# A change to a kernel

A Trainium2 kernel in raw Bass. Each change is traced through the code before it is run; then its result is given, and at the end why.

## The inputs

From the reference program:

~~~python
D_MODEL = 1024
BATCH = 1
SEQ = 256
DEPTH = 1
CHUNK = 64
Q_BLOCK = 128
DSA_HEADS = 8
DSA_HEAD_DIM = D_MODEL // DSA_HEADS
IDX_HEADS = 8
IDX_DIM = 64
IDX_TOPK_MAX = 256
GLA_HEADS = 4
GLA_DK = D_MODEL // 2 // GLA_HEADS
GLA_DV = D_MODEL // GLA_HEADS
GATE_RANK = 16
GATE_TAU = 16.0
N_EXPERTS = 32
TOP_K = 4
D_FF = D_MODEL
SWIGLU_LIMIT = 7.0
SWIGLU_ALPHA = 1.702
EXPERT_BLOCK = 128
EPS = 1e-6
IN_SIZES = (DSA_HEADS * DSA_HEAD_DIM, DSA_HEADS * DSA_HEAD_DIM, DSA_HEADS * DSA_HEAD_DIM,
            IDX_HEADS * IDX_DIM, IDX_DIM, IDX_HEADS,
            GLA_HEADS * GLA_DK, GLA_HEADS * GLA_DK, GLA_HEADS * GLA_DV, GLA_HEADS * GLA_DV,
            GATE_RANK, D_MODEL, D_MODEL)
IN_WIDTH = sum(IN_SIZES)
kernel_name = 'hybrid_dsa_gla_moe_adaln_block'
_drawn_inputs = setup_inputs
def setup_inputs(seed: int = 0) -> dict:
    key = jax.random.key(seed)
    ks = jax.random.split(key, 24)
    D = D_MODEL
    def nrm(k, shape, scale):
        return jax.random.normal(k, shape, jnp.float32) * scale
    return {
        'x': nrm(ks[0], (BATCH, SEQ, D), 1.0),
        'c': nrm(ks[1], (BATCH, D), 1.0),
        'w_ada': nrm(ks[2], (DEPTH, D, 6 * D), D ** -0.5),
        'b_ada': nrm(ks[3], (DEPTH, 6 * D), 0.02),
        'norm1_g': 1.0 + nrm(ks[4], (DEPTH, D), 0.02),
        'w_in': nrm(ks[5], (DEPTH, D, IN_WIDTH), D ** -0.5),
        'w_gate_lr': nrm(ks[6], (DEPTH, GATE_RANK, GLA_HEADS * GLA_DK), GATE_RANK ** -0.5),
        'b_gate': nrm(ks[7], (DEPTH, GLA_HEADS * GLA_DK), 0.1),
        'gla_norm_g': 1.0 + nrm(ks[8], (DEPTH, GLA_DV), 0.02),
        'w_branch_a': nrm(ks[9], (DEPTH, DSA_HEADS * DSA_HEAD_DIM, D), (DSA_HEADS * DSA_HEAD_DIM) ** -0.5),
        'w_branch_b': nrm(ks[10], (DEPTH, GLA_HEADS * GLA_DV, D), (GLA_HEADS * GLA_DV) ** -0.5),
        'w_out': nrm(ks[11], (DEPTH, D, D), D ** -0.5),
        'norm2_g': 1.0 + nrm(ks[12], (DEPTH, D), 0.02),
        'router_w': nrm(ks[13], (DEPTH, D, N_EXPERTS), D ** -0.5),
        'router_b': nrm(ks[14], (DEPTH, N_EXPERTS), 0.01),
        'w_gate_up': nrm(ks[15], (DEPTH, N_EXPERTS, D, 2 * D_FF), D ** -0.5),
        'b_gate_up': nrm(ks[16], (DEPTH, N_EXPERTS, 2 * D_FF), 0.02),
        'w_down': nrm(ks[17], (DEPTH, N_EXPERTS, D_FF, D), D_FF ** -0.5),
        'b_down': nrm(ks[18], (DEPTH, N_EXPERTS, D), 0.02),
        'final_g': 1.0 + nrm(ks[19], (D,), 0.02),
    }
def setup_inputs(seed=0):
    import zlib
    import numpy as np
    out = dict(_drawn_inputs(seed))
    spreads = {}
    factors = {'gla_norm_g': 3.889,
     'b_gate_up': 6.732,
     'b_down': 8.0,
     'final_g': 7.897,
     'router_b': 3.764}
    for name, (base, spread) in spreads.items():
        noise = np.random.default_rng([zlib.crc32(name.encode()), seed]).standard_normal(out[name].shape)
        drawn = base * np.exp(spread * noise) if base else spread * noise
        out[name] = __import__('jax').numpy.asarray(drawn.astype(out[name].dtype))
    for name, factor in factors.items():
        out[name] = (out[name] * factor).astype(out[name].dtype)
    return out
~~~

## The kernel

This version passes the check below. Parts that the changes do not touch are left out, as marked.

~~~python
import itertools
import math
from contextlib import ExitStack
import concourse.bass as bass
from concourse import mybir
F32 = mybir.dt.float32
I32 = mybir.dt.int32
BF16 = mybir.dt.bfloat16
ALU = mybir.AluOpType
ACT = mybir.ActivationFunctionType
AX = mybir.AxisListType
ds = bass.ds
P = 128
CHUNK = 64
# ... lines 15 to 17 left out
TOP_K = 4
LIMIT = 7.0
ALPHA = 1.702
GATE_MOST = LIMIT / (1.0 + math.exp(-ALPHA * LIMIT))
HIDDEN = -1.0e30
GONE = -3.0e38
PAD = -2.0e38
SLOTS = 64
PLAN = (
# ... lines 27 to 35 left out
    + [("ya0", "A"), ("ya1", "A"), ("lg4", "V"), ("lg5", "V"), ("gb2", "V"), ("gb3", "V")]
    + [(f"pt{i}", "A") for i in range(2, 6)] + [(f"o{i}", "V") for i in range(4)] + [("ya2", "A"), ("ya3", "A")]
    + [("ga0", "A"), ("ga1", "A"), ("ga2", "A"), ("ga3", "A"), ("ab0", "V")]
    + [(f"yT{i}", "A") for i in range(4)] + [("gm0", "A"), ("gm1", "A"), ("ab1", "V")]
# ... lines 40 to 46 stand in the diff
FIRST = ["ada0", "ada1", "ada2", "colA", "xT0", "xT2", "ada3", "colB", "xT1", "xT3"]
TAKEN = [(name, TAKER[name]) for name in FIRST] + PLAN[10:]
OUT_COUNT = {name: 1 + sum(1 for _, w in TAKEN[:n] if w == who) for n, (name, who) in enumerate(TAKEN)}
PIECES = (
# ... lines 51 to 54 left out
    + [p for r, (kind, c) in enumerate((k, c) for k in ("ga", "gm", "wa", "wb") for c in range(2))
# ... lines 56 to 59 left out
def hybrid_block(nc, x, c, w_ada, b_ada, norm1_g, w_in, w_gate_lr, b_gate, gla_norm_g, w_branch_a, w_branch_b, w_out,
                 norm2_g, router_w, router_b, w_gate_up, b_gate_up, w_down, b_down, final_g, out):
    _, T, D = x.shape
    TT, KT = T // P, D // P
# ... lines 64 to 69 left out
    E = w_gate_up.shape[1]
    MAXB = E + T * TOP_K // SLOTS
# ... lines 72 to 74 left out
    col, at = {}, 0
# ... lines 76 to 84 left out
    with ExitStack() as ctx:
        KB = 1024
        base = 16512
        def sb(name, at_kb, shape, dt=F32):
            return nc.alloc_sbuf_tensor_at(name, shape, dt, offset=base + int(at_kb * KB))
        def sem(name):
            return ctx.enter_context(nc.semaphore(name))
# ... lines 92 to 145 left out
        ident = sb("ident", 194, [P, P])
        ones = sb("ones", 194.5, [P, P])
        inv32 = sb("inv32", 195, [P, P])
        stack = sb("stack", 197.0, [P, 32])
        before = sb("before", 195.5, [P, P])
# ... lines 151 to 155 left out
        def small(name, shape, dt=F32):
            n = 1
            for s in shape[1:]:
                n *= s
            t = sb(name, m_at[0], shape, dt)
            m_at[0] += (n * 4 + 31) // 32 * 32 / KB
            assert base + m_at[0] * KB <= 229368
            return t
# ... lines 164 to 180 left out
        rs = small("rs", [P, 8])
        rt_a = small("rt_a", [P, 8])
        rt_b = small("rt_b", [P, 8])
        lg = sb("lg", 184, [P, TT, E + TOP_K])
# ... lines 185 to 217 stand in the diff
        gt2q = sb("gt2q", 149.75, [P, 512])
        pick = sb("pick", 151.75, [P, TT, SLOTS], BF16)
        part = [sb(f"part{i}", at, [P, TT, D], BF16) for i, at in enumerate((120, 124, 190))]
# ... lines 221 to 223 left out
        xg = sb("xg", 128, [P, 4, P])
        gx = sb("gx", 130, [P, 512])
        gcl = sb("gcl", 132, [P, 512])
        sig = sb("sig", 134, [P, 512])
        act_t = sb("act_t", 138, [P, 512])
        actT = sb("actT", 140, [P, 4, P])
        ysb = sb("ysb", 142, [P, 512])
        sel = sb("sel", 144, [P, TT, SLOTS])
        selw = sb("selw", 144.5, [P, TT, 2, SLOTS])
        selwT = sb("selwT", 145.5, [P, T])
        wT = sb("wT", 147, [P, P])
        esel = sb("esel", 148, [3 * E, SLOTS], BF16)
# ... lines 236 to 239 left out
        bank = [ctx.enter_context(nc.psum_tensor(f"bank{i}", [P, 512], F32)) for i in range(8)]
        sum_bank = [[bank[6], bank[7]], [bank[0], bank[1]]]
        gu_bank = [bank[4], bank[3]]
        x_bank, a_bank = bank[2], bank[5]
        tile_full = sem("tile_full")
        out_act = sem("out_act")
        out_dve = sem("out_dve")
        piece_in = [sem(f"piece_in{i}") for i in range(NP2)]
        x_in, wsm_in, wgl_in, late_in = (sem(n) for n in ("x_in", "wsm_in", "wgl_in", "late_in"))
        param_in, param_full, param_out = (sem(n) for n in ("param_in", "param_full", "param_out"))
        g2_in, fg_in, brow_in = sem("g2_in"), sem("fg_in"), sem("brow_in")
        modq_ready = sem("modq_ready")
        pool_step, dve_step, act_step = sem("pool_step"), sem("dve_step"), sem("act_step")
        consts_ready = sem("consts_ready")
        gain1_ready = sem("gain1_ready")
        csig_ready, silc_ready, xss_ready, xvar_ready, xroot_ready, xn_ready = (
            sem(n) for n in ("csig_ready", "silc_ready", "xss_ready", "xvar_ready", "xroot_ready", "xn_ready"))
        softp_ready, gsum_ready, gexp_ready, gdiff_ready, gdec_ready, kd_ready = (
            sem(n) for n in ("softp_ready", "gsum_ready", "gexp_ready", "gdiff_ready", "gdec_ready", "kd_ready"))
        rel_used, at_masked, s_ready = sem("rel_used"), sem("at_masked"), sem("s_ready")
        nmx_ready, exp_ready, prob_ready, gsig_ready = sem("nmx_ready"), sem("exp_ready"), sem("prob_ready"), sem("gsig_ready")
# ... lines 261 to 267 stand in the diff
        x2_kept, x2_back = sem("x2_kept"), sem("x2_back")
        gu_in = [sem(f"gu_in{j}") for j in range(8)]
        dn_in = [sem(f"dn_in{j}") for j in range(4)]
        bgu_in, bd_in = sem("bgu_in"), sem("bd_in")
        gu_used = [sem(f"gu_used{j}") for j in range(8)]
        dn_used = [sem(f"dn_used{j}") for j in range(3)]
        bias3_ready = sem("bias3_ready")
        part_ready, left_ready, gate_ready, esel_ready, scaled_act, scaled_dve = (sem(n) for n in ("part_ready", "left_ready", "gate_ready", "esel_ready", "scaled_act", "scaled_dve"))
        sel_ready, gath_full, gx_out, gxT_full, xg_out = (
            sem(n) for n in ("sel_ready", "gath_full", "gx_out", "gxT_full", "xg_out"))
        selw_ready, selwT_full, selw_out = sem("selw_ready"), sem("selwT_full"), sem("selw_out")
        gu_full, gcl_ready, ucl_ready, sig_ready, gs_ready, act_ready = (
            sem(n) for n in ("gu_full", "gcl_ready", "ucl_ready", "sig_ready", "gs_ready", "act_ready"))
        actT_full, actT_out, y_full, y_out, sc_full = (
            sem(n) for n in ("actT_full", "actT_out", "y_full", "y_out", "sc_full"))
        numbers_ready, zrow_ready = sem("numbers_ready"), sem("zrow_ready")
        iota_ready, add_done, last_full = sem("iota_ready"), sem("add_done"), sem("last_full")
        fss_ready, fvar_ready, froot_ready, rs_ready, stored = (
            sem(n) for n in ("fss_ready", "fvar_ready", "froot_ready", "rs_ready", "stored"))
        def tile(name):
            return bank[NUMBER[name] % 8]
        def wait_tile(eng, name):
            eng.wait_ge(tile_full, NUMBER[name] + 1)
# ... lines 291 to 295 left out
        def wait_out(eng, name):
            eng.wait_ge(out_act if TAKER[name] == "A" else out_dve, OUT_COUNT[name])
        class Steps:
# ... lines 299 to 305 left out
            def settle(self):
                self.eng.wait_ge(*self.last)
        block = ctx.enter_context(nc.Block())
        @block.sync
        def _(sp):
            def load_expert_piece(e, j):
                if j < 8:
                    w = w_gate_up[0, e, (j // 2) * 2 * P:(j // 2 + 1) * 2 * P, :].rearrange("(p r) n -> p r n", r=2)
                    sp.dma_start(gu_slot[j][:], w[:, j % 2, :]).then_inc(gu_in[j], 16)
                else:
                    i = j - 8
                    w = w_down[0, e, (i // 2) * 4 * P:(i // 2 + 1) * 4 * P, :].rearrange("(p r) n -> p r n", r=4)
                    sp.dma_start(dn_slot[i][:], w[:, 2 * (i % 2):2 * (i % 2) + 2, :]).then_inc(dn_in[i], 16)
            def land(e, n):
                w, rows, r = ((w_gate_up, slice(n * 2 * P, (n + 1) * 2 * P), 2) if n < 4 else
                              (w_down, slice((n - 4) * 4 * P, (n - 3) * 4 * P), 4))
                src = w[0, e, rows, :] if isinstance(e, int) else w[0, ds(e, 1), rows, :].rearrange("a p n -> (a p) n")
                sp.dma_start(landing[n % 3][:].rearrange("p a n -> p (a n)"),
                             src.rearrange("(p r) n -> p (r n)", r=r)).then_inc(unit_landed[n], 16)
            for n, (kind, i, last) in enumerate(PIECES):
                if n >= NP2:
                    wait_read(sp, PIECES[n - NP2][2])
                sp.dma_start(piece[n % NP2][:], piece_source(kind, i)).then_inc(piece_in[n % NP2], 16)
                if n == 3:
                    sp.dma_start(wsm[:, :, 0:96], columns(w_in, col["ki"], 96)).then_inc(wsm_in, 16)
                    sp.dma_start(wsm[:, :, 96:P], columns(w_in, col["lr"], 32)).then_inc(wsm_in, 16)
                if n == 4:
                    sp.dma_start(wgl[:], w_gate_lr[0]).then_inc(wgl_in, 16)
                if n == 7:
                    sp.dma_start(gng[:], gla_norm_g[0:1, :].to_broadcast([P, DV])).then_inc(late_in, 16)
                    sp.dma_start(wr[:], router_w[0].rearrange("(k p) n -> p k n", p=P)).then_inc(late_in, 16)
                    sp.dma_start(rb[:], router_b[0:1, :]).then_inc(late_in, 16)
                if kind in ("wa", "wb"):
                    wait_tile(sp, "o3")
                    load_expert_piece(0, 8 + 2 * (kind == "wb") + i)
            for j in range(8):
                user = [last for n, (_, _, last) in enumerate(PIECES) if n % NP2 == j // 2][-1]
                wait_read(sp, user)
                load_expert_piece(0, j)
            second_unit_in_place = [gu_in[1], gu_in[3], gu_in[5], gu_in[7], dn_in[1], dn_in[3]]
            for t in range(TT):
                sp.wait_ge(x2_ready, 2 * t + 2)
                sp.dma_start(x2_store[t * P:(t + 1) * P, :], xs[:, t, :]).then_inc(x2_kept, 16)
            sp.wait_ge(h2_ready, 4)
            sp.wait_ge(gate_ready, 3)
            land(1, 0)
            sp.wait_ge(x2_kept, 32)
            sp.wait_ge(gath_full, 1)
            sp.wait_ge(part_ready, 3 * TT)
# ... lines 355 to 369 stand in the diff
            sp.wait_ge(second_unit_in_place[4], 16 * E)
            sp.dma_start(xs[:], x2_store.rearrange("(t p) n -> p t n", p=P)).then_inc(x2_back, 16)
            for t in range(TT):
                for q in range(2):
                    cols_ = slice(512 * q, 512 * q + 512)
                    sp.wait_ge(scaled_dve if t else scaled_act, q + 1)
                    sp.dma_start(out[0, t * P:(t + 1) * P, cols_], final[:, t, cols_]).then_inc(stored, 16)
            sp.wait_ge(stored, 32 * TT)
        @block.gpsimd
        def _(pool):
# ... lines 380 to 405 left out
            pool.dma_start(sc2g[:], norm2_g[0:1, :].to_broadcast([P, D])).then_inc(g2_in, 16)
            for part, dst in ((2, gt1), (3, sh2), (5, gt2), (4, fgb)):
                pool.dma_start(dst[:], b_ada[0:1, part * D:(part + 1) * D].to_broadcast([P, D])).then_inc(brow_in, 16)
# ... lines 409 to 414 left out
            step(nc.gpsimd.iota(steps8[:], [[SLOTS, T // SLOTS]], base=0, channel_multiplier=0,
                                allow_small_or_imprecise_dtypes=True))
            step.settle()
            step(nc.gpsimd.memset(steps8[:, 0:1], -1.0))
            for i in range(3):
# ... lines 420 to 426 stand in the diff
            for q in range(2):
                step.settle()
                step(nc.gpsimd.tensor_copy(gt2q[64 * q:64 * q + 64, :], gt2[64 * q:64 * q + 64, 512 * q:512 * q + 512]), gate_ready)
            pool.wait_ge(bd_in, 64)
            step.settle()
            step(nc.gpsimd.tensor_tensor(bd[:], bd[:], gt2[:], ALU.mult), gate_ready)
            pool.wait_ge(tables_ready, 1)
            with pool.Fori(1, E) as e:
                free = pool.value_load(table_used[0:1, ds(e, 1)], min_val=1, max_val=MAXB + 1)
                for j in range(12):
                    place, there, used = ((gu_slot[j][:], gu_in[j], gu_used[j]) if j < 8 else
# ... lines 438 to 440 left out
                    nc.gpsimd.tensor_copy(place, landing[j // 2 % 3][:, j % 2, :]).then_inc(there, 16)
        @block.scalar
        def _(act):
# ... lines 444 to 450 left out
            def take(name, *ops):
                wait_tile(act, name)
                for n, (o, i, f, kw) in enumerate(ops):
                    ins = A(o, i, f, **kw)
                    if n == len(ops) - 1:
                        step(ins, out_act)
                    else:
                        step(ins)
# ... lines 459 to 472 left out
            take("small", (kiT[0:64, :], tile("small")[0:64, 0:T], ACT.Copy, {}),
                 (kiT[64:P, :], tile("small")[0:64, 0:T], ACT.Copy, {}),
                 (wiT[:], tile("small")[64:64 + IH, 0:T], ACT.Copy, dict(scale=float(IH) ** -0.5)),
                 (lrT[:], tile("small")[96:96 + RANK, 0:T], ACT.Copy, {}))
# ... lines 477 to 555 left out
            for i in range(4):
                wait_tile(act, f"o{i}")
                for j in range(2):
                    step(A(ojunk[:], tile(f"o{i}")[:, j * DV:(j + 1) * DV], ACT.Square,
                           accum_out=sq[:, 2 * i + j:2 * i + j + 1]), oss_ready)
# ... lines 561 to 604 left out
            step(A(warm[:, 1:2], ident[:, 0:1], ACT.Exp))
            for t in range(TT):
                act.wait_ge(rneg_ready, t + 1)
                step(A(eexp[:, t, :], lg[:, t, 0:E], ACT.Exp, bias=nr8[:, t:t + 1]), rexp_ready)
            act.wait_ge(gath_full, 1)
# ... lines 610 to 638 stand in the diff
                    act.wait_ge(add_done, 2 * t + q + 1)
                    step.settle()
                    step(A(junk2[:, 0:512], xs[:, t, 512 * q:512 * q + 512], ACT.Square, accum_out=sq[:, 2 * q + t:2 * q + t + 1]),
# ... lines 642 to 649 left out
        def _(dve):
            V = nc.vector
            step = Steps(dve, dve_step)
            def chain(ins, signal=None):
                step(ins, signal)
                step.settle()
            def inverse_root(n, count, seen, var_ready, root_ready, first=0, done=None):
# ... lines 657 to 659 left out
                dve.wait_ge(root_ready, 1 if n > 1 else first + 1)
# ... lines 661 to 714 left out
            for t in range(TT):
                first = 2 * t * CHUNK + CHUNK
# ... lines 717 to 894 left out
            second_norm(1)
            for n, s_ in enumerate(gu_used + dn_used + [y_full]):
                step(V.memset(primer[:, n:n + 1], 0.0), s_)
# ... lines 898 to 903 stand in the diff
                chain(V.tensor_copy(lg[:, t, 0:E], tile(f"rl{t}")[:, 0:E]), out_dve)
                chain(V.max(r8[:, t, :], lg[:, t, 0:E]))
# ... lines 906 to 976 stand in the diff
                dve.wait_ge(selw_ready, g1_)
# ... lines 978 to 994 stand in the diff
                dve.wait_ge(last_full, t + 1)
                for q in range(2):
                    cols_ = slice(512 * q, 512 * q + 512)
                    step(V.tensor_tensor(xs[:, t, cols_], sum_bank[t][q][:], xs[:, t, cols_], ALU.add), add_done)
# ... lines 999 to 1009 left out
        def _(pe):
            M = nc.tensor.matmul
# ... lines 1012 to 1015 left out
            def begin(name):
                assert PLAN[filled[0]][0] == name, (PLAN[filled[0]][0], name)
                if filled[0] >= 8:
                    wait_out(pe, PLAN[filled[0] - 8][0])
                filled[0] += 1
                return tile(name)
            def full(ins):
                ins.then_inc(tile_full, 1)
# ... lines 1024 to 1060 left out
            nc.tensor.transpose(bank[7][:, 0:4 * KT + GH], param_rows[:], ident[0:4 * KT + GH, 0:4 * KT + GH]).then_inc(param_full, 1)
# ... lines 1062 to 1265 left out
            for t in range(TT):
# ... lines 1267 to 1271 left out
                for r in range(2):
                    wait_out(pe, f"hh{2 * t + r}")
                    for q in range(4):
                        k = 4 * r + q
                        ins = M(ps[32 * q:32 * q + 32, 0:P], wr[:, k, :], h2T[:, k, t * P:(t + 1) * P], start=(r == 0), stop=(r == 1))
                full(ins)
                ps = begin(f"rl{t}")
                M(ps[:, 0:E], ones[0:1, :], rb[:], start=True, stop=False)
                wait_out(pe, f"rp{t}")
                full(M(ps[:, 0:E], rpart[:, t * P:(t + 1) * P], stack[:], start=False, stop=True))
# ... lines 1282 to 1296 stand in the diff
                ins.then_inc(gath_full, 1)
            def gather_transposes(into):
                for j in range(4):
                    ins = nc.tensor.transpose(into[:, j * P:(j + 1) * P],
                                              gx[:].rearrange("p (m i r) -> p m r i", m=2, r=2)[:, j // 2, j % 2, :], ident[:])
                ins.then_inc(gxT_full, 1)
# ... lines 1303 to 1324 stand in the diff
                            start=False, stop=last)
                return ins
            def bias_rows():
                for i in range(4):
# ... lines 1329 to 1343 stand in the diff
                        for q in range(2):
                            cols_ = slice(1024 * u + 512 * q, 1024 * u + 512 * q + 512)
                            ins = M(gu_bank[u][64 * q:64 * q + 64, :], xg[:, k % 4, 64 * (k // 4):64 * (k // 4) + 64],
                                    gu_slot[k][:, cols_], start=(k == 0), stop=(k == KT - 1))
                    ins.then_inc(gu_used[k] if k < KT - 1 else gu_full, 1)
                    if k == 0:
                        for u in range(2):
# ... lines 1351 to 1357 stand in the diff
                    for q in range(2):
                        ins = M(x_bank[64 * q:64 * q + 64, :], pick[:, t, :], part[i][:, t, 512 * q:512 * q + 512],
                                start=(t == 0 and i == 0), stop=(t == TT - 1 and i == 2))
# ... lines 1361 to 1366 stand in the diff
                pe.wait_ge(selw_ready, g1_)
                for t in range(TT):
                    ins = nc.tensor.transpose(gu_bank[0][:, t * P:(t + 1) * P], selw[:, t, :, :].rearrange("p a s -> p (a s)"), ident[:])
                ins.then_inc(selwT_full, 1)
                pe.wait_ge(act_ready, g1_)
# ... lines 1372 to 1380 stand in the diff
                        pe.wait_ge(dn_in[f // 2], landed)
                    for q in range(2):
                        ins = M(a_bank[64 * q:64 * q + 64, :], actT[:, f % 4, 64 * (f // 4):64 * (f // 4) + 64],
# ... lines 1384 to 1392 stand in the diff
            scatter(1, last=True).then_inc(last_full, 1)
_INS = ['x', 'c', 'w_ada', 'b_ada', 'norm1_g', 'w_in', 'w_gate_lr', 'b_gate', 'gla_norm_g', 'w_branch_a', 'w_branch_b',
        'w_out', 'norm2_g', 'router_w', 'router_b', 'w_gate_up', 'b_gate_up', 'w_down', 'b_down', 'final_g']
# ... lines 1396 to 1409 left out
~~~

## The check

Each version is built for the chip and then run in the instruction-level simulator with its race detector on. The run must end, and the outputs must be finite and agree with the reference within bounds. A version can fail by a data race, a semaphore race, a deadlock, NaN or inf, wrong values, a read of memory that it has not written, or a refusal by the build. The simulator fills memory that was never written with NaN and refuses most reads of bytes that still belong to an earlier tile.

## Change 1, to the kernel above

~~~diff
--- before.py
+++ after.py
@@ -40,7 +40,7 @@
     + [("gm2", "A"), ("gm3", "A"), ("ab2", "V"), ("wa0", "V"), ("wa1", "V"), ("ab3", "V")]
     + [("wa2", "V"), ("wa3", "V"), ("ab4", "V"), ("wb0", "V"), ("wb1", "V"), ("ab5", "V")]
     + [("wb2", "V"), ("wb3", "V"), ("ab6", "V"), ("wo0", "V"), ("wo2", "V"), ("ab7", "V"), ("wo1", "V"), ("wo3", "V")]
-    + [("hh0", "A"), ("hh1", "A"), ("rp0", "A"), ("rl0", "V"), ("hh2", "A"), ("hh3", "A"), ("rp1", "A"), ("rl1", "V"), ("rt", "V"), ("te", "V"), ("wt", "A")]
+    + [("hh0", "A"), ("hh1", "A"), ("rp0", "A"), ("rl0", "V"), ("hh2", "A"), ("hh3", "A"), ("rp1", "A"), ("rl1", "V"), ("rt", "V"), ("br", "V"), ("te", "V")]
 )
 NUMBER = {name: n for n, (name, _) in enumerate(PLAN)}
 TAKER = dict(PLAN)
@@ -185,33 +185,38 @@
         lgw = sb("lgw", 184.5, [P, TT, E + TOP_K])
         r8 = sb("r8", 185, [P, TT, 8])
         nr8 = sb("nr8", 185.25, [P, TT])
-        chosen = sb("chosen", 185.5, [P, TT, E])
+        chosen = sb("chosen", 189, [P, TT, 3, E])
         eexp = sb("eexp", 185.75, [P, TT, E])
         wts = sb("wts", 186, [P, TT, E])
         wts4 = sb("wts4", 187.5, [P, TT, 2, E])
         slot_id = sb("slot_id", 186.25, [P, TT, E])
         blocks = sb("blocks", 186.5, [P, E])
         blk_t = sb("blk_t", 186.75, [P, E])
-        cum = sb("cum", 187, [P, E])
-        cumx = sb("cumx", 187.25, [P, E])
-        le = sb("le", 187.5, [MAXB + 1, E])
-        eofc = sb("eofc", 187.75, [MAXB + 1, 1])
-        eofw = sb("eofw", 149.25, [MAXB + 1, 3 * E])
         first_slot = small("first_slot", [P, TT])
+        slot0 = small("slot0", [P, TT])
         steps8 = small("steps8", [P, T // SLOTS])
         over = sb("over", 188.25, [P, E, T // SLOTS])
         rpart = sb("rpart", 152, [P, T])
-        eof = small("eof", [1, MAXB + 1])
-        need_w = small("need_w", [1, MAXB + 1])
-        table_e = small("table_e", [1, MAXB + 1], I32)
-        table_w = small("table_w", [1, MAXB + 1], I32)
-        table_used = small("table_used", [1, E], I32)
-        table_n = small("table_n", [1, 1], I32)
-        number = small("number", [P, 1])
+        table = small("table", [1, 2 * (MAXB + 1) + 2 * E + 1], I32)
+        ends = [0, MAXB + 1, 2 * (MAXB + 1), 2 * (MAXB + 1) + E, 2 * (MAXB + 1) + 2 * E, 2 * (MAXB + 1) + 2 * E + 1]
+        table_e, table_w, table_x, table_used, table_n = (table[0:1, a:b] for a, b in zip(ends, ends[1:]))
+        sorts_row = small("sorts_row", [P, E])
+        sorts_col = small("sorts_col", [3 * E, 1])
+        place_of = small("place_of", [3 * E, E])
+        key_row = sb("key_row", 187, [P, E])
+        dump = sb("dump", 188.75, [3 * E, E])
+        over_col = sb("over_col", 187.25, [3 * E, T // SLOTS])
+        by_rank = sb("by_rank", 149.25, [E, E])
+        blocks_w = sb("blocks_w", 132, [E, 3 * E])
+        first_w = sb("first_w", 132.5, [E, P])
+        by_place = sb("by_place", 133, [E, E])
+        started = sb("started", 133.25, [3 * E, MAXB + 1])
+        blocks_col, key_col, rank_col, place_col, place16, first_col, first1, end_col = (
+            sb(n, 149.375 + i / 32, [3 * E, 1]) for i, n in enumerate(
+                ("blocks_col", "key_col", "rank_col", "place_col", "place16", "first_col", "first1", "end_col")))
         expert_no = small("expert_no", [3 * E, 1])
         of_block = small("of_block", [3 * E, MAXB + 1])
         primer = small("primer", [P, 14])
-        usedf = small("usedf", [1, E])
         iota = small("iota", [P, SLOTS])
         warm = small("warm", [P, 2])
         param_rows = sb("param_rows", 144, [4 * KT + GH, P])
@@ -261,7 +266,7 @@
         oss_ready, ovar_ready, oroot_ready, yb_ready = (sem(n) for n in ("oss_ready", "ovar_ready", "oroot_ready", "yb_ready"))
         merged_ready, x2_ready, x2ss_ready, x2var_ready, x2root_ready, h2_ready = (
             sem(n) for n in ("merged_ready", "x2_ready", "x2ss_ready", "x2var_ready", "x2root_ready", "h2_ready"))
-        eofc_ready = sem("eofc_ready")
+        ranks_ready, places_ready, wt_full, wt_out = (sem(n) for n in ("ranks_ready", "places_ready", "wt_full", "wt_out"))
         rneg_ready, rexp_ready, chosen_ready, wts_ready, tables_ready = (
             sem(n) for n in ("rneg_ready", "rexp_ready", "chosen_ready", "wts_ready", "tables_ready"))
         unit_landed = [sem(f"unit_landed{n}") for n in range(6)]
@@ -355,15 +360,20 @@
             sp.wait_ge(left_ready, 2 * TT)
             land(1, 1)
             land(1, 2)
-            def land_rest(e):
+            def expert_at(place):
+                return sp.value_load(table_x[0:1, ds(place, 1)], min_val=0, max_val=E - 1)
+            def land_rest(place):
+                expert = expert_at(place)
                 for n in range(3, 6):
-                    sp.wait_ge(second_unit_in_place[n - 3], 16 * e + 16)
-                    land(e, n)
-            with sp.Fori(1, E - 1) as e:
-                land_rest(e)
+                    sp.wait_ge(second_unit_in_place[n - 3], 16 * place + 16)
+                    land(expert, n)
+            sp.wait_ge(tables_ready, 1)
+            with sp.Fori(1, E - 1) as place:
+                land_rest(place)
+                expert = expert_at(sp.snap(place + 1))
                 for n in range(3):
-                    sp.wait_ge(second_unit_in_place[n + 3], 16 * e + 16)
-                    land(sp.snap(e + 1), n)
+                    sp.wait_ge(second_unit_in_place[n + 3], 16 * place + 16)
+                    land(expert, n)
             land_rest(E - 1)
             sp.wait_ge(second_unit_in_place[3], 16 * E)
             sp.dma_start(fgl[:], final_g.rearrange("(a n) -> a n", a=1).to_broadcast([P, D])).then_inc(fg_in, 16)
@@ -420,7 +430,17 @@
                 step(nc.gpsimd.iota(expert_no[E * i:E * (i + 1), :], [[0, 1]], base=0, channel_multiplier=1,
                                     allow_small_or_imprecise_dtypes=True))
                 step.settle()
-            step(nc.gpsimd.iota(number[:], [[0, 1]], base=0, channel_multiplier=1,
+            step(nc.gpsimd.memset(sorts_row[:], float(SLOTS)))
+            step(nc.gpsimd.memset(sorts_col[:], float(SLOTS)))
+            step.settle()
+            step(nc.gpsimd.memset(sorts_row[:, 0:2], 0.0))
+            for i in range(3):
+                step(nc.gpsimd.memset(sorts_col[E * i:E * i + 2, :], 0.0))
+            for i, first in enumerate((6, 3, 5, 2, 7, 4)):
+                step(nc.gpsimd.iota(place_of[:, 5 * i:5 * i + 5], [[6, 5]], base=first, channel_multiplier=0,
+                                    allow_small_or_imprecise_dtypes=True))
+            step.settle()
+            step(nc.gpsimd.iota(place_of[:, 30:32], [[1, 2]], base=0, channel_multiplier=0,
                                 allow_small_or_imprecise_dtypes=True), numbers_ready)
             wait_out(pool, "ab7")
             pool.wait_ge(bias3_ready, 1)
@@ -610,29 +630,33 @@
             step(A(gx[:], x_bank[:], ACT.Copy), gx_out)
             act.wait_ge(gxT_full, 1)
             step(A(xg[:].rearrange("p j s -> p (j s)"), x_bank[:], ACT.Copy), xg_out)
-            take("wt", (wT[:], tile("wt")[:, 0:P], ACT.Copy, {}))
             act.wait_ge(gate_ready, 3)
             for i in range(3):
                 for t in range(TT):
                     if i > 0:
                         act.wait_ge(left_ready, TT * (i - 1) + t + 1)
                     step(A(part[i][:, t, :], (left if i else h2)[:, t, :], ACT.Copy), part_ready)
+            act.wait_ge(wt_full, 1)
+            A(wT[:], x_bank[:, 0:P], ACT.Copy).then_inc(wt_out, 1)
             act.wait_ge(tables_ready, 1)
-            nb = act.value_load(table_n[0:1, 0:1], min_val=1, max_val=MAXB)
-            with act.Fori(0, nb) as g:
-                g1_ = act.snap(g + 1)
-                g2_ = act.snap(g + 2)
+            nb = act.value_load(table_n, min_val=E, max_val=MAXB)
+            def act_block(g1_, g2_):
                 act.wait_ge(gu_full, g1_)
                 A(sig[:], gu_bank[0][:], ACT.Sigmoid, scale=ALPHA).then_inc(sig_ready, 1)
-                act.wait_ge(gath_full, g2_)
-                A(gx[:], x_bank[:], ACT.Copy).then_inc(gx_out, 1)
+                if g2_ is not None:
+                    act.wait_ge(gath_full, g2_)
+                    A(gx[:], x_bank[:], ACT.Copy).then_inc(gx_out, 1)
                 act.wait_ge(actT_full, g1_)
                 A(actT[:].rearrange("p c s -> p (c s)"), a_bank[:], ACT.Copy).then_inc(actT_out, 1)
-                act.wait_ge(gxT_full, g2_)
-                A(xg[:].rearrange("p j s -> p (j s)"), x_bank[:], ACT.Copy).then_inc(xg_out, 1)
+                if g2_ is not None:
+                    act.wait_ge(gxT_full, g2_)
+                    A(xg[:].rearrange("p j s -> p (j s)"), x_bank[:], ACT.Copy).then_inc(xg_out, 1)
                 act.wait_ge(selwT_full, g1_)
                 act.wait_ge(sc_full, g1_)
                 A(selwT[:], gu_bank[0][:, 0:T], ACT.Copy).then_inc(selw_out, 1)
+            with act.Fori(0, act.snap(nb - 1)) as g:
+                act_block(act.snap(g + 1), act.snap(g + 2))
+            act_block(nb, None)
             step(A(warm[:, 0:1], ident[:, 0:1], ACT.Sqrt))
             for t in range(TT):
                 for q in range(2):
@@ -898,6 +922,8 @@
             step(V.memset(selwT[:], 0.0), selw_out)
             step(V.memset(ysb[:], 0.0), y_out)
             step(V.memset(zrow[:], 0.0), zrow_ready)
+            dve.wait_ge(numbers_ready, 1)
+            step(V.tensor_scalar(esel[:], ones[0:3 * E, 0:SLOTS], expert_no[:], None, ALU.is_gt), esel_ready)
             step(V.memset(lg[:, :, E:E + TOP_K], PAD))
             for t in range(TT):
                 wait_tile(dve, f"rl{t}")
@@ -906,71 +932,96 @@
                 step(V.tensor_scalar(nr8[:, t:t + 1], r8[:, t, 0:1], -1.0, None, ALU.mult), rneg_ready)
                 chain(V.memset(r8[:, t, TOP_K:8], PAD))
                 chain(V.match_replace(lgw[:, t, :], r8[:, t, :], lg[:, t, :], GONE))
-                step(V.tensor_scalar(chosen[:, t, :], lgw[:, t, 0:E], GONE, None, ALU.is_equal), chosen_ready)
+                step(V.tensor_scalar(chosen[:, t, :, :], lgw[:, t:t + 1, 0:E].to_broadcast([P, 3, E]), GONE, None, ALU.is_equal),
+                     chosen_ready)
             wait_tile(dve, "rt")
             for t in range(TT):
-                step(V.scalar_tensor_tensor(first_slot[:, t:t + 1], tile("rt")[:, t * E:t * E + 1], 1.0, chosen[:, t, 0:1],
+                step(V.scalar_tensor_tensor(first_slot[:, t:t + 1], tile("rt")[:, t * E:t * E + 1], 1.0, chosen[:, t, 0, 0:1],
                                             ALU.add, ALU.mult))
             step.settle()
             for t in range(TT):
                 ins = V.tensor_scalar(sel[:, t, :], iota[:], 1.0, first_slot[:, t:t + 1], ALU.add, ALU.is_equal)
             ins.then_inc(sel_ready, 1)
-            counts = tile("rt")[:, TT * E:TT * E + E]
-            dve.wait_ge(numbers_ready, 1)
-            chain(V.tensor_tensor(over[:], counts.unsqueeze(2).to_broadcast([P, E, T // SLOTS]),
-                                  steps8[:].unsqueeze(1).to_broadcast([P, E, T // SLOTS]), ALU.is_gt))
+            counts, counts_col = tile("rt")[:, TT * E:TT * E + E], tile("rt")[0:3 * E, (TT + 1) * E:(TT + 1) * E + 1]
+            chain(V.tensor_tensor(over_col[:], counts_col.to_broadcast([3 * E, T // SLOTS]), steps8[0:3 * E, :], ALU.is_gt))
+            step(V.tensor_tensor(over[:], counts.unsqueeze(2).to_broadcast([P, E, T // SLOTS]),
+                                 steps8[:].unsqueeze(1).to_broadcast([P, E, T // SLOTS]), ALU.is_gt))
+            chain(V.tensor_reduce(blocks_col[:], over_col[:], AX.X, ALU.add))
             chain(V.tensor_reduce(blocks[:], over[:], AX.X, ALU.add))
-            chain(V.tensor_tensor_scan(cum[:], ones[:, 0:E], blocks[:], 0.0, ALU.mult, ALU.add))
-            chain(V.tensor_scalar(le[:], cum[0:MAXB + 1, :], number[0:MAXB + 1, :], None, ALU.is_le))
-            chain(V.tensor_reduce(eofc[:], le[:], AX.X, ALU.add))
-            step(V.tensor_copy(eofw[:], eofc[:].to_broadcast([MAXB + 1, 3 * E])), eofc_ready)
-            chain(V.tensor_tensor(cumx[:], cum[:], blocks[:], ALU.subtract))
-            for t in range(TT):
-                chain(V.scalar_tensor_tensor(slot_id[:, t, :], cumx[:], float(SLOTS), tile("rt")[:, t * E:(t + 1) * E],
-                                             ALU.mult, ALU.add), out_dve if t == 1 else None)
-                chain(V.scalar_tensor_tensor(slot_id[:, t, :], slot_id[:, t, :], 1.0, chosen[:, t, :], ALU.add, ALU.mult))
-                chain(V.tensor_scalar(slot_id[:, t, :], slot_id[:, t, :], -1.0, None, ALU.add))
-            wait_tile(dve, "te")
-            step(V.tensor_scalar(of_block[:], tile("te")[0:3 * E, 0:MAXB + 1], expert_no[:], None, ALU.is_equal))
-            chain(V.tensor_scalar(eof[:], tile("te")[0:1, 0:MAXB + 1], float(E - 1), None, ALU.min), out_dve)
-            step(V.tensor_copy(table_e[:], eof[:]))
-            step(V.tensor_scalar(need_w[:], eof[:], 16.0, 16.0, ALU.mult, ALU.add))
-            chain(V.tensor_scalar(usedf[:], cumx[0:1, :], 1.0, None, ALU.add))
-            step(V.tensor_copy(table_w[:], need_w[:]))
-            step(V.tensor_copy(table_used[:], usedf[:]))
-            chain(V.tensor_copy(table_n[:], cum[0:1, E - 1:E]), tables_ready)
-            step(V.tensor_scalar(esel[:], ones[0:3 * E, 0:SLOTS], of_block[:, 0:1], None, ALU.mult), esel_ready)
+            step(V.scalar_tensor_tensor(key_col[:], blocks_col[:], sorts_col[:], expert_no[:], ALU.mult, ALU.subtract))
+            chain(V.tensor_tensor(key_row[:], blocks[:], sorts_row[:], ALU.mult))
+            chain(V.tensor_tensor(key_row[:], key_row[:], iota[:, 0:E], ALU.subtract))
+            step(V.tensor_scalar(blocks_w[:], ones[0:E, 0:3 * E], blocks_col[0:E, :], None, ALU.mult))
+            chain(V.scalar_tensor_tensor(dump[:], key_row[0:3 * E, :], key_col[:], ones[0:3 * E, 0:E], ALU.is_gt, ALU.mult,
+                                         accum_out=rank_col[:]))
+            step(V.tensor_scalar(by_rank[:], iota[0:E, 0:E], rank_col[0:E, :], None, ALU.is_equal), ranks_ready)
+            chain(V.scalar_tensor_tensor(dump[:], iota[0:3 * E, 0:E], rank_col[:], place_of[:], ALU.is_equal, ALU.mult,
+                                         accum_out=place_col[:]))
+            step(V.tensor_scalar(by_place[:], iota[0:E, 0:E], place_col[0:E, :], None, ALU.is_equal))
+            chain(V.tensor_scalar(place16[:], place_col[:], 16.0, 16.0, ALU.mult, ALU.add))
+            wait_tile(dve, "br")
+            chain(V.scalar_tensor_tensor(dump[:], place_of[:], place_col[:], tile("br")[0:3 * E, 0:E], ALU.is_lt, ALU.mult,
+                                         accum_out=first_col[:]), out_dve)
+            step(V.tensor_scalar(started[:], iota[0:3 * E, 0:MAXB + 1], first_col[:], None, ALU.is_ge))
+            chain(V.tensor_tensor(end_col[:], first_col[:], blocks_col[:], ALU.add))
+            step(V.tensor_scalar(first1[:], first_col[:], 1.0, None, ALU.add))
+            step(V.tensor_scalar(first_w[:], ones[0:E, :], first_col[0:E, :], None, ALU.mult))
+            step.settle()
+            step(V.scalar_tensor_tensor(of_block[:], iota[0:3 * E, 0:MAXB + 1], end_col[:], started[:], ALU.is_lt, ALU.mult),
+                 places_ready)
             for t in range(TT):
                 dve.wait_ge(rexp_ready, t + 1)
                 step.settle()
-                chain(V.scalar_tensor_tensor(wts[:, t, :], eexp[:, t, :], 1.0, chosen[:, t, :], ALU.mult, ALU.mult,
+                chain(V.scalar_tensor_tensor(wts[:, t, :], eexp[:, t, :], 1.0, chosen[:, t, 0, :], ALU.mult, ALU.mult,
                                              accum_out=rt_a[:, t:t + 1]))
                 chain(V.reciprocal(rt_b[:, t:t + 1], rt_a[:, t:t + 1]))
                 chain(V.tensor_scalar(wts[:, t, :], wts[:, t, :], rt_b[:, t:t + 1], None, ALU.mult))
                 step(V.tensor_copy(wts4[:, t, :, :], wts[:, t, :].unsqueeze(1).to_broadcast([P, 2, E])), wts_ready)
+            chain(V.tensor_scalar(slot0[:], first_slot[:], -1.0, None, ALU.add))
             def select(e):
                 for t in range(TT):
                     ins = V.tensor_scalar(pick[:, t, :], iota[:], slot_id[:, t, ds(e, 1)], None, ALU.is_equal)
                 ins.then_inc(sel_ready, 1)
-            def select_weights(e, g):
-                one = slice(0, 1) if isinstance(e, int) else ds(e, 1)
-                if not isinstance(e, int):
-                    V.tensor_scalar(esel[:], ones[0:3 * E, 0:SLOTS], of_block[:, g], None, ALU.mult).then_inc(esel_ready, 1)
+            def select_weights(e):
                 for t in range(TT):
-                    ins = V.tensor_scalar(selw[:, t, :, :], iota[:].unsqueeze(1).to_broadcast([P, 2, SLOTS]),
-                                          slot_id[:, t, one], wts[:, t, one], ALU.is_equal, ALU.mult)
+                    if e is None:
+                        slot, weight = slot0[:, t:t + 1], wts[:, t, 0:1]
+                    else:
+                        slot, weight = slot_id[:, t, ds(e, 1)], wts[:, t, ds(e, 1)]
+                    ins = V.tensor_scalar(selw[:, t, :, :], iota[:].unsqueeze(1).to_broadcast([P, 2, SLOTS]), slot, weight,
+                                          ALU.is_equal, ALU.mult)
                 ins.then_inc(selw_ready, 1)
-            select_weights(0, slice(0, 1))
-            dve.wait_ge(gath_full, 1)
-            for i in range(2):
+            wait_tile(dve, "te")
+            chain(V.tensor_copy(table[:], tile("te")[0:1, 0:ends[5]]), tables_ready)
+            select_weights(None)
+            def subtract_part(i):
                 for t in range(TT):
                     dve.wait_ge(part_ready, TT * i + t + 1)
                     if i:
                         dve.wait_ge(left_ready, TT)
                     step(V.tensor_tensor(left[:, t, :], (left if i else h2)[:, t, :], part[i][:, t, :], ALU.subtract), left_ready)
+            dve.wait_ge(gath_full, 1)
+            subtract_part(0)
+            for t in range(TT):
+                chain(V.scalar_tensor_tensor(slot_id[:, t, :], tile("te")[:, 256:256 + E], float(SLOTS), tile("rt")[:, t * E:(t + 1) * E],
+                                             ALU.mult, ALU.add), out_dve if t == 1 else None)
+                chain(V.scalar_tensor_tensor(slot_id[:, t, :], slot_id[:, t, :], 1.0, chosen[:, t, 0, :], ALU.add, ALU.mult))
+                chain(V.tensor_scalar(slot_id[:, t, :], slot_id[:, t, :], -1.0, None, ALU.add))
+            subtract_part(1)
             dve.wait_ge(gate_ready, 3)
-            nb = dve.value_load(table_n[0:1, 0:1], min_val=1, max_val=MAXB)
-            with dve.Fori(0, nb) as g:
+            nb = dve.value_load(table_n, min_val=E, max_val=MAXB)
+            def activation(g1_):
+                dve.wait_ge(gu_full, g1_)
+                V.tensor_scalar(gu_bank[1][:], gu_bank[1][:], LIMIT + 1.0, 1.0 - LIMIT, ALU.min, ALU.max).then_inc(ucl_ready, 1)
+                dve.wait_ge(sig_ready, g1_)
+                V.scalar_tensor_tensor(gcl[:], gu_bank[0][:], LIMIT, sig[:], ALU.min, ALU.mult).then_inc(gs_ready, 1)
+                dve.wait_ge(gs_ready, g1_)
+                dve.wait_ge(ucl_ready, g1_)
+                V.scalar_tensor_tensor(act_t[:], gcl[:], GATE_MOST, gu_bank[1][:], ALU.min, ALU.mult).then_inc(act_ready, 1)
+            def scale_y(after):
+                dve.wait_ge(y_full, after)
+                V.tensor_tensor(ysb[:], a_bank[:], gt2q[:], ALU.mult).then_inc(y_out, 1)
+            with dve.Fori(0, dve.snap(nb - 1)) as g:
                 g1_ = dve.snap(g + 1)
                 e = dve.value_load(table_e[0:1, ds(g + 1, 1)], min_val=0, max_val=E - 1)
                 dve.wait_ge(gath_full, g1_)
@@ -978,17 +1029,13 @@
                 V.tensor_scalar(iota[:], iota[:], float(SLOTS), None, ALU.add).then_inc(iota_ready, 1)
                 dve.wait_ge(iota_ready, g1_)
                 select(e)
-                dve.wait_ge(gu_full, g1_)
-                V.tensor_scalar(gu_bank[1][:], gu_bank[1][:], LIMIT + 1.0, 1.0 - LIMIT, ALU.min, ALU.max).then_inc(ucl_ready, 1)
-                dve.wait_ge(sig_ready, g1_)
-                V.scalar_tensor_tensor(gcl[:], gu_bank[0][:], LIMIT, sig[:], ALU.min, ALU.mult).then_inc(gs_ready, 1)
-                dve.wait_ge(gs_ready, g1_)
-                dve.wait_ge(ucl_ready, g1_)
-                V.scalar_tensor_tensor(act_t[:], gcl[:], GATE_MOST, gu_bank[1][:], ALU.min, ALU.mult).then_inc(act_ready, 1)
+                activation(g1_)
                 dve.wait_ge(selwT_full, g1_)
-                select_weights(e, ds(g + 1, 1))
-                dve.wait_ge(y_full, dve.snap(g + 2))
-                V.tensor_tensor(ysb[:], a_bank[:], gt2q[:], ALU.mult).then_inc(y_out, 1)
+                V.tensor_scalar(esel[:], ones[0:3 * E, 0:SLOTS], of_block[:, ds(g + 1, 1)], None, ALU.mult).then_inc(esel_ready, 1)
+                select_weights(e)
+                scale_y(dve.snap(g + 2))
+            activation(nb)
+            scale_y(dve.snap(nb + 1))
             dve.wait_ge(gu_in[0], 16 * E)
             dve.wait_ge(x2_back, 16)
             for t in range(TT):
@@ -1282,15 +1329,17 @@
             ps = begin("rt")
             keep_busy(ps, 5)
             pe.wait_ge(chosen_ready, 1)
-            M(ps[:, 0:E], before[:], chosen[:, 0, :], start=True, stop=True)
-            M(ps[:, E:3 * E], ones[:], chosen[:, 0:1, :].to_broadcast([P, 2, E]), start=True, stop=False)
+            M(ps[:, 0:E], before[:], chosen[:, 0, 0, :], start=True, stop=True)
+            M(ps[:, E:3 * E], ones[:], chosen[:, 0, 0:2, :], start=True, stop=False)
             pe.wait_ge(chosen_ready, 2)
-            M(ps[:, E:2 * E], before[:], chosen[:, 1, :], start=False, stop=False)
-            full(M(ps[:, 2 * E:3 * E], ones[:], chosen[:, 1, :], start=False, stop=True))
-            def gather(into, between):
+            M(ps[:, E:2 * E], before[:], chosen[:, 1, 0, :], start=False, stop=False)
+            M(ps[:, 2 * E:3 * E], ones[:], chosen[:, 1, 0, :], start=False, stop=True)
+            for t in range(TT):
+                ins = M(ps[0:3 * E, 3 * E:3 * E + 1], chosen[:, t, :, :].rearrange("p c e -> p (c e)"), ones[:, 0:1],
+                        start=(t == 0), stop=(t == TT - 1))
+            full(ins)
+            def gather(into):
                 for t in range(TT):
-                    if t == 1:
-                        between()
                     for q in range(2):
                         ins = M(into[64 * q:64 * q + 64, :], sel[:, t, :], h2[:, t, 512 * q:512 * q + 512],
                                 start=(t == 0), stop=(t == TT - 1))
@@ -1303,22 +1352,26 @@
             wait_out(pe, "rl0")
             keep_busy(bank[6], 3)
             pe.wait_ge(sel_ready, 1)
-            def expert_of_block():
-                ps = begin("te")
-                pe.wait_ge(eofc_ready, 1)
-                full(M(ps[0:3 * E, 0:MAXB + 1], eofw[:], ident[0:MAXB + 1, 0:MAXB + 1], start=True, stop=True))
-            gather(x_bank, expert_of_block)
+            gather(x_bank)
             pe.wait_ge(zrow_ready, 1)
             for t in range(TT):
                 for q in range(2):
                     M(sum_bank[t][q][:], zrow[0:1, 0:P], zrow[:], start=True, stop=False)
-            pe.wait_ge(tables_ready, 1)
-            nb = pe.value_load(table_n[0:1, 0:1], min_val=1, max_val=MAXB)
+            ps = begin("br")
+            pe.wait_ge(ranks_ready, 1)
+            full(M(ps[0:3 * E, 0:E], blocks_w[:], by_rank[:], start=True, stop=True))
             pe.wait_ge(gx_out, 1)
             gather_transposes(x_bank)
-            ps = begin("wt")
-            pe.wait_ge(wts_ready, TT)
-            full(nc.tensor.transpose(ps[:, 0:P], wts4[:].rearrange("p t q e -> p (t q e)"), ident[:]))
+            def block_tables():
+                ps = begin("te")
+                pe.wait_ge(places_ready, 1)
+                for (a, b), which, rows in zip(zip(ends, ends[1:]), (expert_no, place16, expert_no, first1, blocks_col),
+                                               (of_block, of_block, by_place, by_place, ones)):
+                    M(ps[0:1, a:b], which[0:E, :], rows[0:E, 0:b - a], start=True, stop=True)
+                full(M(ps[:, 256:256 + E], first_w[:], ident[0:E, 0:E], start=True, stop=True))
+            def weight_transposes():
+                pe.wait_ge(wts_ready, TT)
+                nc.tensor.transpose(x_bank[:, 0:P], wts4[:].rearrange("p t q e -> p (t q e)"), ident[:]).then_inc(wt_full, 1)
             def scatter(t, last=False):
                 for q in range(2):
                     ins = M(sum_bank[t][q][:], selwT[64 * q:64 * q + 64, t * P:(t + 1) * P], ysb[64 * q:64 * q + 64, :],
@@ -1329,15 +1382,9 @@
                     t, q = divmod(i, 2)
                     M(sum_bank[t][q][:], wT[E * i:E * (i + 1), :], bd[E * i:E * (i + 1), 512 * q:512 * q + 512], start=False, stop=False,
                       tile_position=(E * i, 0))
-            wait_out(pe, "te")
-            wait_out(pe, "rt")
-            with pe.Fori(0, nb) as g:
-                g1_ = pe.snap(g + 1)
-                g2_ = pe.snap(g + 2)
-                landed = pe.value_load(table_w[0:1, ds(g, 1)], min_val=16, max_val=16 * E)
+            def gate_up(landed, g1_, beside=()):
                 pe.wait_ge(xg_out, g1_)
                 pe.wait_ge(esel_ready, g1_)
-                pe.wait_ge(selw_out, g1_)
                 for k in range(KT):
                     pe.wait_ge(gu_in[k], landed)
                     for u in range(2):
@@ -1351,7 +1398,9 @@
                             for q in range(2):
                                 cols_ = slice(1024 * u + 512 * q, 1024 * u + 512 * q + 512)
                                 M(gu_bank[u][64 * q:64 * q + 64, :], esel[:], bias3[:, cols_], start=False, stop=False)
-                pe.wait_ge(part_ready, 3 * TT)
+                    if 1 <= k <= len(beside):
+                        beside[k - 1]()
+            def next_rows(g2_):
                 pe.wait_ge(sel_ready, g2_)
                 sources = [(t, i) for t in range(TT) for i in range(3)]
                 for t, i in sources:
@@ -1361,6 +1410,7 @@
                         if t == 0 and i == 0 and q == 0:
                             ins.then_inc(gu_used[KT - 1], 1)
                 ins.then_inc(gath_full, 1)
+            def down(landed, g1_, g2_):
                 pe.wait_ge(y_out, g1_)
                 scatter(0)
                 pe.wait_ge(gs_ready, g1_)
@@ -1372,9 +1422,12 @@
                 for j in range(4):
                     ins = nc.tensor.transpose(a_bank[:, j * P:(j + 1) * P], act_t[:].rearrange("p (m r) -> p r m", r=4)[:, j, :], ident[:])
                 ins.then_inc(actT_full, 1)
-                pe.wait_ge(gx_out, g2_)
-                gather_transposes(x_bank)
+                if g2_ is not None:
+                    pe.wait_ge(gx_out, g2_)
+                    gather_transposes(x_bank)
                 scatter(1).then_inc(sc_full, 1)
+                if g2_ is None:
+                    bias_rows()
                 pe.wait_ge(actT_out, g1_)
                 for f in range(KT):
                     if f % 2 == 0:
@@ -1384,9 +1437,26 @@
                                 dn_slot[f // 2][:, f % 2, 512 * q:512 * q + 512], start=(f == 0), stop=(f == KT - 1))
                     if f % 2 == 1:
                         ins.then_inc(dn_used[f // 2] if f < KT - 1 else y_full, 1)
+            wait_out(pe, "br")
+            gate_up(16, 1, (block_tables, weight_transposes))
+            pe.wait_ge(tables_ready, 1)
+            nb = pe.value_load(table_n, min_val=E, max_val=MAXB)
+            pe.wait_ge(part_ready, 3 * TT)
+            wait_out(pe, "te")
+            wait_out(pe, "rt")
+            pe.wait_ge(wt_out, 1)
             pe.wait_ge(gate_ready, 3)
-            wait_out(pe, "wt")
-            bias_rows()
+            with pe.Fori(0, pe.snap(nb - 1)) as g:
+                g1_ = pe.snap(g + 1)
+                g2_ = pe.snap(g + 2)
+                landed = pe.value_load(table_w[0:1, ds(g, 1)], min_val=16, max_val=16 * E)
+                next_rows(g2_)
+                pe.wait_ge(selw_out, g1_)
+                down(landed, g1_, g2_)
+                landed_next = pe.value_load(table_w[0:1, ds(g + 1, 1)], min_val=16, max_val=16 * E)
+                gate_up(landed_next, g2_)
+            pe.wait_ge(selw_out, nb)
+            down(16 * E, nb, None)
             pe.wait_ge(selw_out, pe.snap(nb + 1))
             pe.wait_ge(y_out, pe.snap(nb + 1))
             scatter(0, last=True).then_inc(last_full, 1)
~~~

### Trace

1. Hunks in order.
   - PLAN tail: "rt","te","wt" become "rt","br","te", all three taken by "V".
   - Buffers: `chosen` moves to 189 as [P,TT,3,E]. The tables merge into `table`. New sort buffers sit at 187 to 189, at 149.25, and in `gcl`'s bytes from 132.
   - Semaphores: `eofc_ready` goes; `ranks_ready`, `places_ready`, `wt_full`, `wt_out` come.
   - sync: experts are loaded by place through `table_x`, after `tables_ready`.
   - gpsimd: `number` goes; `sorts_row`, `sorts_col`, `place_of` are made and signal `numbers_ready`.
   - scalar: `wT` comes from `x_bank`; the last block is peeled off the loop.
   - vector: ranks, places and first blocks; `table` is copied from "te"; `slot_id` is formed later, from "te" and "rt"; the last block is peeled.
   - tensor: counts column in "rt", new "br" and "te" matmuls, first `gate_up` ahead of the loop, `down`/`gate_up` rotated.

2. Space. MAXB = 32 + 256*4/64 = 48. In `small`, the removed tiles are four of 49 words (224 B each), two of 128 B and two of 32 B: 1216 B. The added ones are `slot0` 32, `table` (98+64+1 = 163 words) 672, `sorts_row` 128, `sorts_col` 32 and `place_of` 128: 992 B. The pool shrinks, so its assert stays satisfied.

3. Fixed addresses. `over` holds 512 B, 188.25 to 188.75; `dump` ends at 188.875; `chosen` holds 2*3*32*4 = 768 B, 189 to 189.75, below `part[2]` at 190. `by_rank` ends at 149.375, the eight columns end at 149.625, and `gt2q` starts at 149.75. `key_row` and `over_col` end before `wts4` at 187.5. No printed neighbour is hit.

4. Do `first_w`, `by_place`, `started` and `blocks_w`, inside `gcl` (132 to 134), get overwritten early? `gcl` is first written in `activation`, after `dve.wait_ge(gu_full, g1_)`. `gu_full` comes from the last matmul of `gate_up`, after the "te" matmuls in program order, and the Trainium skill's TensorE page says matmuls complete in order. This closes.

5. Engine operands. The "te" matmuls use `which[0:E, :]` (32 x 1) against `rows[0:E, 0:b-a]`; the widest is 49 columns, with total columns 163, and `first_w` lands at 256 to 287 of 512. Each `start=True` group is a single matmul on its own columns, so a cleared bit loses no sum. In "rt", the counts column starts a new group at column 96 after the earlier groups are stopped. Nothing is added to those later.

6. `numbers_ready`: the final `place_of` iota signals it, after a settle. The six strided lists 6,12,..; 3,9,..; 5,11,..; 2,8,..; 7,13,..; 4,10,.. cover 2 to 31 over 30 columns, and columns 30 and 31 hold 0 and 1. A permutation.

7. Tile release counts. `OUT_COUNT[name]` is one plus the number of earlier entries of TAKEN with the same taker, and TAKEN follows PLAN after its first ten. Let N be the count of "rl1". Then "rt" = N+1, "br" = N+2, "te" = N+3, all on `out_dve`, by `eng.wait_ge(out_act if TAKER[name] == "A" else out_dve, OUT_COUNT[name])`.

8. Which vector instructions raise `out_dve` after "rl1"? In the old text there were two: the `slot_id` instruction at t == 1 ("rt", N+1), then the `eof` minimum ("te", N+2), in PLAN order. In the new text:
   - the `first_col` instruction ends `accum_out=first_col[:]), out_dve)`, giving N+1;
   - the table copy is `chain(V.tensor_copy(table[:], tile("te")[0:1, 0:ends[5]]), tables_ready)`, with no `out_dve`;
   - the `slot_id` instruction has `out_dve if t == 1 else None`, giving N+2.

   So there are two increments for three tiles, and "br" is released ahead of "rt" although PLAN numbers it after. The body of `Steps` is left out; its calls pass one signal, and the old counts fit one increment each.

9. Can PE pass `wait_out(pe, "br")`? It needs `out_dve` >= N+2. Start of the sequence: PE issues the gather, the zero rows, then `begin("br")`, whose wait is for the tile eight back, "hh1", already taken by ACT. `ranks_ready` is raised by the `by_rank` instruction. PE writes "br", waits `gx_out` 1 (ACT has it after `gath_full` 1), issues the gather transposes, defines its helpers and arrives at `wait_out(pe, "br")`.

10. DVE meanwhile passes `wait_tile(dve, "br")`, reads it and sets `out_dve` to N+1. It goes on through `started`, `end_col`, `of_block` (`places_ready` 1) and the two weight trips, whose `rexp_ready` waits belong to ACT work done before `gath_full`. It then stops at `wait_tile(dve, "te")`. The N+2 increment stands after this, in the `slot_id` loop, which itself reads `tile("te")[:, 256:256 + E]`.

11. Who fills "te"? Only `block_tables`, called as `beside[0]` inside `gate_up(16, 1, (block_tables, weight_transposes))` at k = 1. That call follows `wait_out(pe, "br")` on the same queue. PE waits for N+2; DVE gives N+2 only after "te"; "te" needs PE past the wait. The cycle is closed. Could another engine raise `out_dve`? The changed ACT lines use `out_act`-free semaphores (`wt_out`, `gx_out`), and gpsimd only waits. No printed line breaks the cycle.

12. Even past that point, `wait_out(pe, "te")` wants N+3, and step 8 finds nothing in the printed code reaching it. This is a second stop on the same semaphore.

13. Where is "rt"? The old code wrote `sum_bank` (6, 7, 0, 1) and `x_bank` (2) before the "rt", "te" and "wt" reads were finished, so three consecutive tiles must lie in banks 3, 4, 5: "rt" is bank 3. That is `gu_bank[1]`. A first `gate_up` ahead of the `slot_id` reads would overwrite "rt" at k = 0. The count N+2 happens to demand the `slot_id` read first, which is exactly what cannot come. With any weaker wait the values in "rt" would be lost, but the stall precedes this.

14. Remaining: gpsimd waits on `tables_ready`, raised only after "te", so it stalls too; sync stalls sooner, at its `part_ready` wait. ACT stops in its `part` loop at the `left_ready` wait for i = 1, since DVE raises `left_ready` only after its "te" wait; `act.wait_ge(wt_full, 1)`, raised at k = 2 of the same `gate_up`, stands behind that. The peeled loops balance: for nb blocks, `gath_full` reaches 1 + (nb-1) = nb, `gate_up` runs nb times, `gu_used[7]` gets its primer plus nb-1, and `selw_out` reaches nb+1. None of it is reached.

15. Weighing: the cycle in steps 9 to 11 holds on every schedule, before the first expert block. The missing third release (step 12) and the bank 3 overlap (step 13) lie behind it. The forecast is a hang with PE at its wait for "br" and DVE at its wait for "te".

Verdict before the run: it deadlocks (chance of passing: 4 in 100).

### Result

The version was refused by the build.

~~~text
AssertionError: scalar_tensor_tensor: in0 and in1 cannot both be in PSUM; an instruction reads at most one non-scalar input from PSUM (copy one to SBUF first)
  line 1477, in kernel: hybrid_block(nc, *args, out)
  line 673, in hybrid_block: @block.vector
  line 1006, in _: chain(V.scalar_tensor_tensor(slot_id[:, t, :], tile("te")[:, 256:256 + E], float(SLOTS), tile("rt")[:, t * E:(t + 1) * E],
~~~

## Why change 1 failed

Another version passed the same check. Against the failing version (the hunks that bear on the fault; 3 others are left out):

~~~diff
--- before.py
+++ after.py
@@ -204,6 +204,7 @@
         sorts_col = small("sorts_col", [3 * E, 1])
         place_of = small("place_of", [3 * E, E])
         key_row = sb("key_row", 187, [P, E])
+        ranks = sb("ranks", 188, [P, TT, E])
         dump = sb("dump", 188.75, [3 * E, E])
         over_col = sb("over_col", 187.25, [3 * E, T // SLOTS])
         by_rank = sb("by_rank", 149.25, [E, E])
@@ -959,6 +962,7 @@
                                          accum_out=place_col[:]))
             step(V.tensor_scalar(by_place[:], iota[0:E, 0:E], place_col[0:E, :], None, ALU.is_equal))
             chain(V.tensor_scalar(place16[:], place_col[:], 16.0, 16.0, ALU.mult, ALU.add))
+            step(V.tensor_copy(ranks[:].rearrange("p t e -> p (t e)"), tile("rt")[:, 0:TT * E]), out_dve)
             wait_tile(dve, "br")
             chain(V.scalar_tensor_tensor(dump[:], place_of[:], place_col[:], tile("br")[0:3 * E, 0:E], ALU.is_lt, ALU.mult,
                                          accum_out=first_col[:]), out_dve)
@@ -1003,7 +1007,7 @@
             dve.wait_ge(gath_full, 1)
             subtract_part(0)
             for t in range(TT):
-                chain(V.scalar_tensor_tensor(slot_id[:, t, :], tile("te")[:, 256:256 + E], float(SLOTS), tile("rt")[:, t * E:(t + 1) * E],
+                chain(V.scalar_tensor_tensor(slot_id[:, t, :], tile("te")[:, 256:256 + E], float(SLOTS), ranks[:, t, :],
                                              ALU.mult, ALU.add), out_dve if t == 1 else None)
                 chain(V.scalar_tensor_tensor(slot_id[:, t, :], slot_id[:, t, :], 1.0, chosen[:, t, 0, :], ALU.add, ALU.mult))
                 chain(V.tensor_scalar(slot_id[:, t, :], slot_id[:, t, :], -1.0, None, ALU.add))
~~~

The build rule decides the case. The message says an instruction "reads at most one non-scalar input from PSUM", and the Trainium skill's PSUM page gives the same limit for VectorE.

The changed `slot_id` line has `in0` = `tile("te")[:, 256:256 + E]` and `in1` = `tile("rt")[:, t * E:(t + 1) * E]`. `tile()` returns `bank[NUMBER[name] % 8]`, and each bank comes from `nc.psum_tensor`. Both are [P, E] tensors, so neither counts as a scalar. The assertion fires while the vector block is being traced, before any wait can execute.

The kernel before the change passed because the first input was `cumx[:]`, an SBUF tile. Only `tile("rt")` was in PSUM. The change moved the first-slot numbers into "te" and left the second operand alone.

The repair cures this. It allocates `ranks` in SBUF (2·32·4 = 256 B from 188, ending at 188.25 where `over` starts). It copies `tile("rt")[:, 0:TT * E]` into it, and passes `ranks[:, t, :]` as `in1`, so one PSUM input remains. The `step.settle()` calls after later chained instructions stand between the copy and its first use.

On a chip. The build refuses this version, so no program exists and nothing reaches a chip.

The trace in hindsight. Step 8 named the `slot_id` instruction but looked only at its signal, `out_dve`. Step 10 quoted its "te" read and step 13 mentioned its "rt" read, but neither put the two together. Step 5, on operands, examined matmuls alone. All of them assumed the vector operands were legal, so step 15 forecast a hang for a version that the build refuses. The `bank` definition, set beside the removed `cumx[:]` operand, shows two PSUM inputs, and a build refusal comes before any hang.

Steps 7 to 12 appear sound on the printed code but were not run: two `out_dve` increments for three tiles leave PE waiting for "br" before it fills "te". The passing version does not have this fault. Its `ranks` copy carries `out_dve` ahead of the "br" read, so "rt", "br" and "te" release in PLAN order. That copy also answers step 13, because "rt" is saved before bank 3 is reused.

Step 14 missed another hazard, not run. `gate_up(landed_next, g2_)` waits for `xg_out` and `esel_ready`, yet ACT copies `selwT` out of `gu_bank[0]` after raising `xg_out`, so no printed wait orders that read before the new matmul.

To carry over. When a change moves an operand of a two-input VectorE instruction from an SBUF tile to a PSUM result, check where the other tensor input lives before tracing semaphores.
